# A change to a kernel

A Trainium2 kernel in Tile. Each change is traced through the code before it is run; then its result is given, and at the end why.

## The inputs

From the reference program:

~~~python
D_MODEL = 1024
BATCH = 1
SEQ = 512
DEPTH = 2
GRID_W = 64
CTX_LEN = 256
HEAD_DIM = 64
N_HEADS = D_MODEL // HEAD_DIM
HEADS_A = N_HEADS // 2
HEADS_B = N_HEADS - HEADS_A
GQA_GROUP = 4
KV_A = HEADS_A // GQA_GROUP
KV_B = HEADS_B // GQA_GROUP
WINDOW = 128
Q_BLOCK = 128
HEADS_C = D_MODEL // (2 * HEAD_DIM)
FFN_HIDDEN = ((8 * D_MODEL // 3 + 255) // 256) * 256
ROPE_THETA = 10000.0
EPS = 1e-6
NEG_INF = -1e30
N_EVEN = (DEPTH + 1) // 2
N_ODD = DEPTH // 2
EVEN_IN = (HEADS_A + 2 * KV_A + HEADS_B + 2 * KV_B) * HEAD_DIM
EVEN_OUT = (HEADS_A + HEADS_B) * HEAD_DIM
ODD_IN = 3 * 2 * HEADS_C * HEAD_DIM
ODD_OUT = HEADS_C * 2 * HEAD_DIM
kernel_name = "hybrid_dit_window_axial_diff_prefix"
_drawn_inputs = setup_inputs
def setup_inputs(seed: int = 0) -> dict:
    key = jax.random.key(seed)
    ks = jax.random.split(key, 26)
    f32 = jnp.float32
    def nrm(k, shape, s):
        return jax.random.normal(k, shape, f32) * s
    def gain(k, shape):
        return 1.0 + 0.02 * jax.random.normal(k, shape, f32)
    D, F, d = D_MODEL, FFN_HIDDEN, HEAD_DIM
    return {
        "x": nrm(ks[0], (BATCH, SEQ, D), 1.0),
        "c": nrm(ks[1], (BATCH, D), 1.0),
        "ctx": nrm(ks[2], (BATCH, CTX_LEN, D), 1.0),
        "c_ctx": nrm(ks[3], (D,), 1.0),
        "mod_w": nrm(ks[4], (DEPTH, D, 6 * D), 0.5 * D ** -0.5),
        "mod_b": nrm(ks[5], (DEPTH, 6 * D), 0.02),
        "norm_mix_w": gain(ks[6], (DEPTH, D)),
        "norm_ffn_w": gain(ks[7], (DEPTH, D)),
        "ev_w_in": nrm(ks[8], (N_EVEN, D, EVEN_IN), D ** -0.5),
        "ev_w_out": nrm(ks[9], (N_EVEN, EVEN_OUT, D), EVEN_OUT ** -0.5),
        "ev_qn_a": gain(ks[10], (N_EVEN, d)),
        "ev_kn_a": gain(ks[11], (N_EVEN, d)),
        "ev_qn_b": gain(ks[12], (N_EVEN, d)),
        "ev_kn_b": gain(ks[13], (N_EVEN, d)),
        "ev_sink_a": nrm(ks[14], (N_EVEN, HEADS_A), 0.5),
        "od_w_in": nrm(ks[15], (N_ODD, D, ODD_IN), D ** -0.5),
        "od_w_out": nrm(ks[16], (N_ODD, ODD_OUT, D), ODD_OUT ** -0.5),
        "od_qn": gain(ks[17], (N_ODD, d)),
        "od_kn": gain(ks[18], (N_ODD, d)),
        "od_lq1": nrm(ks[19], (N_ODD, d), 0.1),
        "od_lk1": nrm(ks[20], (N_ODD, d), 0.1),
        "od_lq2": nrm(ks[21], (N_ODD, d), 0.1),
        "od_lk2": nrm(ks[22], (N_ODD, d), 0.1),
        "od_subln": gain(ks[23], (N_ODD, 2 * d)),
        "ffn_w_in": nrm(ks[24], (DEPTH, D, 2 * F), D ** -0.5),
        "ffn_w_out": nrm(ks[25], (DEPTH, F, D), F ** -0.5),
    }
def setup_inputs(seed=0):
    import zlib
    import numpy as np
    out = dict(_drawn_inputs(seed))
    spreads = {}
    factors = {'norm_mix_w': 8.0,
     'norm_ffn_w': 6.625,
     'ev_qn_a': 8.0,
     'ev_kn_a': 8.0,
     'ev_qn_b': 8.0,
     'ev_kn_b': 8.0,
     'ev_sink_a': 8.0,
     'od_qn': 8.0,
     'od_kn': 8.0,
     'od_lq1': 8.0,
     'od_lk1': 8.0,
     'od_lq2': 37.516,
     'od_lk2': 8.0,
     'od_subln': 197.35}
    for name, (base, spread) in spreads.items():
        noise = np.random.default_rng([zlib.crc32(name.encode()), seed]).standard_normal(out[name].shape)
        drawn = base * np.exp(spread * noise) if base else spread * noise
        out[name] = __import__('jax').numpy.asarray(drawn.astype(out[name].dtype))
    for name, factor in factors.items():
        out[name] = (out[name] * factor).astype(out[name].dtype)
    return out
~~~

## The kernel

This version passes the check below. Parts that the changes do not touch are left out, as marked.

~~~python
import math
from contextlib import ExitStack, contextmanager
import numpy as np
import concourse.bass as bass
import concourse.tile as tile
from concourse import mybir
from concourse._compat import with_exitstack
F32 = mybir.dt.float32
F32R = mybir.dt.float32r
BF16 = mybir.dt.bfloat16
AF = mybir.ActivationFunctionType
ALU = mybir.AluOpType
AX = mybir.AxisListType
AP = bass.AP
P = 128
D = 1024
KT = D // P
SEQ = 512
CTX = 256
NT = (SEQ + CTX) // P
NTX = SEQ // P
TOK = SEQ + CTX
HD = 64
FFN = 2816
NF = FFN // P
# ... lines 26 to 29 left out
CTX_FIRST = (4, 5, 0, 1, 2, 3)
# ... lines 31 to 38 left out
    step, n = dims[-1]
# ... lines 40 to 46 left out
def backbone(es: ExitStack, tc: tile.TileContext, x, c, ctx, c_ctx, mod_w, mod_b, norm_mix_w, norm_ffn_w,
# ... lines 48 to 51 left out
    PSUM = bass.MemoryType.PSUM
    cp = es.enter_context(tc.tile_pool(name="cp", bufs=1))
    keep = es.enter_context(tc.tile_pool(name="keep", bufs=1))
    small = es.enter_context(tc.tile_pool(name="small", bufs=6))
    dram = es.enter_context(tc.tile_pool(name="dram", bufs=1, space=bass.MemoryType.DRAM))
    p_1 = es.enter_context(tc.tile_pool(name="p_1", bufs=1, space=PSUM))
    p_sc = None
    turn = {"acc": 0, "tr": 0, "sum": 0}
    def phase_pool(name, side="left", **kw):
        return tc.tile_pool(name=name, bufs=1, side=side, reuse_waits="tile", **kw)
    class Pool:
        def __init__(self, name, side="left", **kw):
            self.cm = phase_pool(name, side, **kw)
            self.pool = self.cm.__enter__()
        def close(self):
            self.cm.__exit__(None, None, None)
    def raw_tile(shape, name):
        return keep.tile(shape, F32, name=name, tag="raw", bufs=2)
    def acc_tile(name, n=512, one=None):
        if one is None:
            one = turn["acc"] = 1 - turn["acc"]
        return p_1.tile([P, 512], F32, name=name, tag=f"acc{one}")[:, :n]
    def z_tile(name, shape):
        return acc_tile(name).rearrange("p (k c) -> p k c", c=P)
    def tr_tile(name, shape, dt=F32, one=None):
        if one is None:
            one = turn["tr"] = 1 - turn["tr"]
        return p_1.tile(shape, dt, name=name, tag=f"tr{one}")
    @contextmanager
    def behind(*names):
        with ExitStack() as st:
            for name in names:
                if name in turn:
                    st.enter_context(tc.issue_after(turn[name].ins))
            yield
    def f32(ap):
        return ap.bitcast(F32)
# ... lines 89 to 91 left out
    rows = start.pool.tile([48, P], F32, name="rows")
# ... lines 93 to 106 left out
    nc.scalar.copy(maskb, mk)
    neghalf = cp.tile([P, 8], F32, name="neghalf")
    nc.gpsimd.memset(neghalf, -0.5)
    nc.scalar.activation(rows[0:16, :], rows[0:16, :], AF.Silu)
    pcol = tr_tile("pcol", [P, 48])
    nc.tensor.transpose(pcol, rows, ident[0:48, 0:48])
    cols = cp.tile([P, 48], F32, name="cols")
    nc.vector.tensor_copy(cols, pcol)
    pb = tr_tile("pb", [P, 96])
    nc.tensor.transpose(pb, brows, ident[0:96, 0:96])
    bcol = cp.tile([P, 2, 6, KT], F32, name="bcol")
    nc.vector.tensor_copy(bcol.rearrange("p l j k -> p (l j k)"), pb)
    s_pad = cp.tile([P, KT, 32], F32, name="s_pad")
    nc.gpsimd.memset(s_pad, 0.0)
    nc.vector.tensor_copy(s_pad[:, :, 0:2], cols[:, 0:16].rearrange("p (i k) -> p k i", i=2))
    sel2 = cst[:, C_S2:C_S2 + 2]
    def rsqrt(ss, n, inv, tag):
        r = small.tile([P, n], F32, name="rs_" + tag, tag="rs_" + tag)
        nc.gpsimd.tensor_scalar(r, ss, inv, EPS, ALU.mult, ALU.add)
        nc.gpsimd.tensor_tensor(r, r, neghalf[:, :n], ALU.pow)
# ... lines 127 to 133 stand in the diff
            wide.pool.tile([P, 1024], F32, name="mod", tag="sc", bufs=2)[:, :width]
        kp = KT // pieces
        for pc in range(pieces):
            w = new_tile([P, kp, width], "modw")
            nc.sync.dma_start(
                w, mod_w[l, pc * kp * P:(pc + 1) * kp * P, c0:c0 + width].rearrange("(j p) n -> p j n", p=P))
            for a in range(kp):
                k = pc * kp + a
                j = k % 4
                nc.tensor.matmul(ps[32 * j:32 * j + 32, :], s_pad[:, k, :], w[:, a, :],
# ... lines 144 to 196 stand in the diff
        if part in (1, 4):
            f = 0 if part == 1 else 1
            w0 = 16 + 16 * f + 8 * l
            nc.vector.scalar_tensor_tensor(aff[l][:, f, k0:k1, 0:streams], mc, 1.0,
                                           bc(cols[:, w0 + k0:w0 + k1], 2, streams), ALU.add, ALU.mult)
    gmem = {}
    def gate_mem(l, part, i, bank=None):
        ps = tr_tile("gps", [KT, P]) if bank is None else p_1.tile([KT, P], F32, name="gps", tag=bank)
        nc.tensor.transpose(ps, modc[l][:, part, :, i], ident)
        row = small.tile([KT, P], F32, name="grow", tag="grow", bufs=2)
        nc.vector.tensor_copy(row, ps)
        mem = gmem[l, part, i] = dram.tile([KT, P], F32, name="gmem", tag=f"gmem{l}{part}{i}")
        nc.sync.dma_start(mem, row)
    def gate_row(l, part, i, pool):
        if (l, part, i) not in gmem:
            gate_mem(l, part, i)
        g = pool.tile([P, D], F32, name=f"g{i}", tag=f"g{i}")
        with tc.issue_after(turn["load"].ins):
            nc.sync.dma_start(g, dram_rows(gmem[l, part, i].rearrange("k p -> (k p)")))
        return g
    hT = [[keep.tile([P, KT, SEQ], F32R, name=f"hT{j}", tag=f"hT{j}"), None] for j in range(2)]
    def ctx_room(shape, dtype, name):
        return [keep.tile(shape, dtype, name=f"{name}{j}", tag=f"hTc{j}") for j in range(2)]
    def open_ctx():
# ... lines 221 to 227 left out
    def norm_steps(t, xt, l, f, pool, tags=(("nh", 2), ("nhc", 2)), room=None, bank=tr_tile, to=None):
# ... lines 229 to 238 left out
        for g in range(2):
# ... lines 240 to 243 left out
            for k in range(4):
                kk = 4 * g + k
# ... lines 246 to 250 left out
            hi, lo = (to(j, g) if to else tile_T(j, t)[:, ks] for j in range(2))
# ... lines 252 to 257 left out
    def unit(pool, views, shape, bufs, name, sub=None, new_tile=raw_tile):
        raw = new_tile(shape, name + "r")
        for dst, src in views(raw):
            turn["load"] = nc.sync.dma_start(dst, src)
        p_hi, p_lo = pool if isinstance(pool, tuple) else (pool, pool)
        hi = p_hi.tile(shape, F32R, name=name + "h", tag="whi", bufs=bufs)
        lo = p_lo.tile(shape, F32R, name=name + "l", tag="wlo", bufs=bufs)
        nc.scalar.copy(hi, raw)
        (sub or nc.vector).tensor_sub(lo, raw, f32(hi))
        return hi, lo
# ... lines 268 to 331 left out
        parts = [p for p in ((0, 0, nq), (1, nq, nk)) if p[2]]
# ... lines 333 to 344 left out
    def project(ps, t, ws, c0, c1, ks=range(KT)):
# ... lines 346 to 352 left out
    def residual(xt, ps, g, n, pool=None, eng=nc.vector, rb=2):
        tmp = ps if pool is None else pool.tile([P, 512], F32, name="rtmp", tag="rtmp", bufs=rb)
# ... lines 355 to 357 left out
        hi = pool.tile(shape, F32R, name=tag + "h", tag=tag + "h", bufs=bufs)
        lo = pool.tile(shape, F32R, name=tag + "l", tag=tag + "l", bufs=bufs)
        turn[tag] = nc.scalar.copy(hi, src), nc.vector.tensor_sub(lo, src, f32(hi))
        return hi, lo
    def weights0(b, wp, sub, new_tile=raw_tile):
# ... lines 363 to 366 left out
            def views(raw, u=u):
                for c0, c1, s in ((0, 256, qc), (256, 320, kc), (320, 384, vc)):
                    yield raw[:, :, c0:c1], ev_w_in[0, u * 256:(u + 1) * 256, s:s + c1 - c0].rearrange(
                        "(j p) n -> p j n", p=P)
# ... lines 371 to 432 left out
        P4 = mp.tile([P, 4, TOK], F32, name="Pt", tag="Pt", bufs=2)
# ... lines 434 to 505 left out
            def views(raw, u=u):
                for j in range(3):
                    yield raw[:, :, j * P:(j + 1) * P], od_w_in[
                        0, u * 256:(u + 1) * 256, j * D + h * P:j * D + (h + 1) * P].rearrange(
                        "(j p) n -> p j n", p=P)
# ... lines 511 to 515 left out
        banks = {}
# ... lines 517 to 605 left out
        nc.scalar.activation(oc, av, AF.Copy, scale=rc[:, 0:1])
# ... lines 607 to 611 left out
    def out_units(wp, w_out, subs=(nc.gpsimd,), rooms=(raw_tile,)):
        ws = []
        for k in range(KT):
            def views(raw, k=k):
                yield raw, w_out[0, k * P:(k + 1) * P, :]
            ws.append(unit(wp, views, [P, D], 8, "wo", subs[k % len(subs)], rooms[k % len(rooms)]))
        return ws
    class OutProj:
# ... lines 620 to 623 left out
        def operand(self, t):
# ... lines 625 to 627 left out
            if self.l == 0:
                nc.scalar.copy(ohi, self.o_t[t])
                nc.gpsimd.tensor_sub(olo, self.o_t[t], f32(ohi))
                return
            for q in range(2):
                pt = tr_tile("opt", [P, 4, P])
                for k in range(4):
                    kk = 4 * q + k
                    nc.tensor.transpose(pt[:, k, :], self.o_t[t][:, kk * P:(kk + 1) * P], ident)
                nc.scalar.copy(ohi[:, 4 * q:4 * q + 4], pt)
                nc.vector.tensor_sub(olo[:, 4 * q:4 * q + 4], pt, f32(ohi[:, 4 * q:4 * q + 4]))
        def sums(self, t, bank=None, pool=None, add=nc.vector):
            ohi, olo = tile_T(0, t), tile_T(1, t)
            for n in range(2):
                ps = acc_tile("ops", one=bank)
                for k in range(KT):
                    a, b = (z[:, n * 512:(n + 1) * 512] for z in self.ws[k])
                    nc.tensor.matmul(ps, ohi[:, k, :], a, start=k == 0, stop=False)
                    nc.tensor.matmul(ps, ohi[:, k, :], b, start=False, stop=False)
                    nc.tensor.matmul(ps, olo[:, k, :], a, start=False, stop=k == KT - 1)
                residual(self.xs[t], ps, self.g[0 if t < NTX else 1], n, pool, add, 1)
# ... lines 649 to 661 stand in the diff
            i = QUARTERS.index(name) % 2
            if not i:
                wide.append(raw_tile([P, 2, 4, P], "wr"))
            return wide[-1][:, i]
        return first_raw
    def gate_up_blocks(l, N, H, order, first_raw, next_raw, ring, ahead, early, tmp, deep, hid, singles, z, after, done=None):
        raw, sums, ops, psum, tmps = {}, {}, {}, {}, {}
        def uses(f, p):
            return p[:2] if p in plain else PRODUCTS[p][0]
        plain = [w + th for w in QUARTERS for th in "12"]
        steps = [s for s in order if not callable(s)]
# ... lines 673 to 678 stand in the diff
                for name in QUARTERS:
                    c0 = loaded * P + (FFN if name[0] == "U" else 0)
                    u = int(name[1]) - 1
                    w = raw[loaded, name] = (first_raw if loaded == 0 else next_raw)(name)
                    turn["load"] = nc.sync.dma_start(
                        w, ffn_w_in[l, u * 512:(u + 1) * 512, c0:c0 + P].rearrange("(j p) n -> p j n", p=P))
                loaded += 1
        def source(n):
            if n >= len(need):
                return
            f, name = need[n]
            load(f)
# ... lines 691 to 695 left out
            else:
                w = tr_tile("ws", [P, 4, P])
                a, b, op = {"S1": ((f, "U1"), (f, "U2"), ALU.add), "S2": ((f, "S1"), (f, "G1"), ALU.subtract),
                            "S4": ((f, "G2"), (f, "S2"), ALU.subtract)}[name]
                nc.vector.tensor_tensor(w, raw[a], raw[b], op)
            raw[f, name] = w
        def operand(n):
            source(n + 1)
            if n < len(need):
                w = raw[need[n]]
                hi, lo = early[n] if n < len(early) else (
# ... lines 707 to 718 stand in the diff
                psum[f, i] = z("pz") if b == 2 else singles.pool.tile([P, 512], F32, name=f"p{b}", tag=f"p{b}", bufs=2)
            return psum[f, i]
        def product(f, p):
            whi, wlo = ops[f, uses(f, p)]
            if p in plain:
                b, th = f"B{p[1:]}", int(p[2]) - 1
                ps = bank(f, (int(p[0] == "U"), th))[:, :N]
                first, final = p[1] == "1", p[1] == "2"
            else:
                _, b, i = PRODUCTS[p]
                ps = bank(f, i)[:, :N]
                first, final = p in ("P1", "P2", "P5"), p in ("P2", "P3", "P4")
            for k in range(4):
                for q, (w, h) in enumerate(((whi, 0), (whi, 1), (wlo, 0))):
                    nc.tensor.matmul(ps, w[:, k, :], H[b][h][:, k, :], start=first and k == 0 and q == 0,
# ... lines 734 to 740 stand in the diff
                if (f, "cg") not in tmps:
                    tmps[f, "cg"] = tmp.tile([P, 2 * N], F32, name="cg", tag="cg", bufs=deep)
                return tmps[f, "cg"]
            if p == "P1":
                copied("s1")
            elif p == "P5":
                copied("s5")
            elif p == "P6":
                copied("s2")
            elif p in ("P2", "P3"):
                a, s = (0, "s1") if p == "P2" else (1, "s2")
                nc.vector.tensor_add(gates()[:, a * N:(a + 1) * N], ps, tmps[f, s])
                if p == "P3":
                    nc.scalar.activation(gates(), gates(), AF.Silu)
            elif p == "P7":
                tmps[f, "c2"] = bank(f, 0)[:, N:2 * N] if N <= 256 else small_tile()
                nc.vector.tensor_add(tmps[f, "c2"], ps, tmps[f, "s5"])
            elif p == "P4":
# ... lines 759 to 773 stand in the diff
            with behind(*((after,) if n >= len(early) else ())):
                operand(n)
            n += 1
        for s in order:
            if callable(s):
                s()
                continue
            product(*s)
            for _ in range(2 if i > 2 else 0):
# ... lines 783 to 821 stand in the diff
                nc.tensor.matmul(ps, hh, b, start=False, stop=False)
# ... lines 823 to 835 stand in the diff
                done(t, n)
    def way_out1(xs, hidr, pool, places_w, places_h):
        banks = [p_1.tile([P, 512], F32, name="dps", tag=tag) for tag in ("tr0", "tr1", "acc0", "acc1")]
        banks += [singles.pool.tile([P, 512], F32, name="dps", tag=tag, bufs=2) for tag in ("p0", "p0", "p1", "p1")]
        places = [(t, n) for t in range(NTX) for n in range(2)]
        held = 4
        ready = {}
        def ready_hid(f):
            def views(raw):
                yield raw, ffn_w_out[1, f * P:(f + 1) * P, :]
            if f < len(places_w):
                raw = raw_tile([P, D], "wdr")
                turn["load"] = nc.sync.dma_start(raw, ffn_w_out[1, f * P:(f + 1) * P, :])
                w, h = places_w[f], places_h[f]
                split_into(w, raw.rearrange("p (k c) -> p k c", k=4))
                split_into(h, hidr[f].rearrange("p (k c) -> p k c", k=2))
            else:
                w = [z.rearrange("p (k c) -> p k c", k=4) for z in unit(pool, views, [P, D], 5, "wd")]
                h = [pool.tile([P, 2, SEQ // 2], F32R, name=name, tag=name, bufs=5) for name in ("hdh", "hdl")]
                split_into(h, hidr[f].rearrange("p (k c) -> p k c", k=2))
            ready[f] = h, w
        def sums(f, i):
            (t, n), ps = places[i], banks[i]
            hh, hl = (z[:, t // 2, t % 2 * P:(t % 2 + 1) * P] for z in ready[f][0])
            a, b = (z[:, 2 * n:2 * n + 2, :] for z in ready[f][1])
            nc.tensor.matmul(ps, hh, a, start=f == 0, stop=False)
            nc.tensor.matmul(ps, hh, b, start=False, stop=False)
            nc.tensor.matmul(ps, hl, a, start=False, stop=f == NF - 1)
# ... lines 864 to 875 left out
    class Pairs:
# ... lines 877 to 884 left out
        def step(self):
# ... lines 886 to 907 left out
        return start.pool.tile(shape, F32, name=name, tag="mw", bufs=6)
    def start_mod(n):
        for part in range(2):
            mod_chunk(0, part, n, raw_tile if n == 3 and part == 0 else start_tile, start.pool, f"acc{part}", p_sc)
    p_sc = Pool("p_sc0", space=PSUM)
    wp = Pool("mw0", "right")
    xs = {t: load_x(t) for t in CTX_FIRST[:2]}
# ... lines 915 to 921 left out
        nc.scalar.activation(h, xs[t], AF.Square, accum_out=ss)
# ... lines 923 to 953 left out
    for _ in proj:
# ... lines 955 to 957 left out
    for b in range(4):
        order = CTX_FIRST if b < 3 else tuple(range(NT))
# ... lines 960 to 967 left out
        if b == 3:
# ... lines 969 to 971 left out
            wp = Pool("w0", "right")
            opa = Pool("opa", "right")
            xs = [None] * NT
# ... lines 975 to 977 left out
        for t in order:
            for hp in range(2):
# ... lines 980 to 985 left out
                if b == 3 and hp == 0 and t == 3:
                    room = [z[:, 0] for z in ctx_room([P, 1, KT, P], F32, "nroom")]
# ... lines 988 to 998 left out
                if proj:
                    with tc.high_priority(60):
                        next(proj)
            for _ in range(MODS0[b] if t % 2 or not proj else 0):
                if mods:
                    mod_chunk(*mods.pop(0), raw_tile, at.pool, "acc0")
        if b == 1:
            for i in range(2):
                gate_mem(0, 2, i)
# ... lines 1008 to 1011 left out
    for t in (4, 5):
        oproj.sums(t)
    odd.close()
    at.close()
    half = TOK // 2
    nh_tiles = half // P
    blk = Pool("blk0")
    rawh = Pool("rawh0")
# ... lines 1020 to 1026 stand in the diff
        h = wide[:, :D].rearrange("p (k c) -> p k c", c=P)
        c0 = (t - nh_tiles) * P
        norms[t] = norm_steps(t, xs[t], 0, 1, None, room=(h, [z[:, :, c0:c0 + P] for z in rh]),
                              bank=tr_tile if t < NT - 1 else z_tile, to=lambda j, g, c0=c0: b2[g][j][:, :, c0:c0 + P])
        with tc.high_priority(300):
            if t < NT - 1:
                for _ in norms[t]:
                    pass
            else:
                next(norms[t])
    opa.close()
    wp.close()
    p_sc.close()
    singles = Pool("singles0", space=PSUM)
    blkt = Pool("blkt0", "right")
# ... lines 1042 to 1058 stand in the diff
            split_into(H["T1"], t1)
            nc.vector.tensor_sub(b22, b22, t1)
            split_into(H["T2"], b22)
            split_into(H["T3"], b12)
    def last_difference():
        h21, l21 = (f32(z) for z in H["B21"])
        b22 = rh[1]
        with tc.high_priority(300):
            nc.vector.tensor_sub(b22, h21, b22)
            nc.vector.tensor_add(b22, b22, l21)
            split_into(H["T4"], b22)
        rawh.close()
# ... lines 1071 to 1119 stand in the diff
            def call():
                with tc.high_priority(300):
                    for _ in late_norms[t]:
                        pass
            return call
        def done0(t, n):
            if n == 0:
                return
            if t < NTX:
                nc.sync.dma_start(out[0, t * P:(t + 1) * P, :], xs[t])
            late_norms[t] = norm_steps(t, xs[t], 1, 0, out0.pool, (("nh", 2), ("nhc", 1)))
# ... lines 1131 to 1142 stand in the diff
                pass
# ... lines 1144 to 1154 stand in the diff
    subln = at.pool.tile([P, P], F32, name="subln")
    nc.sync.dma_start(subln, dram_rows(od_subln[0]))
    nc.vector.tensor_scalar(subln, subln, 1.0 - LAM_INIT, None, ALU.mult)
    nlam = neg_lambda(at.pool)
    states = [Pool(f"state{i}") for i in range(3)]
    state = [None] * 8
    late = []
    def stream():
        for h in range(8):
            proj = in_proj1(h, tabs, wp.pool, states[(7 - h) % 3].pool, wh, at.pool, late)
            state[h] = next(proj)
            yield from proj
    tiles = stream()
    emitted = 0
    def emit(n):
        nonlocal emitted
        while emitted < min(n, 8 * NT):
            next(tiles)
            emitted += 1
    emit(NT)
    o_t = [keep.tile([P, D], F32, name=f"o{t}", tag="xo", bufs=6) for t in range(NTX)]
    xs = [None] * NTX
    for h in range(8):
# ... lines 1178 to 1186 stand in the diff
                wp = Pool("w1", "right")
                opa = Pool("opa", "right")
                ws = out_units(wp.pool, od_w_out, (nc.gpsimd, nc.vector), (raw_tile, raw_tile, lambda shape, name:
                               opa.pool.tile(shape, F32, name=name, tag="wor", bufs=1)))
                oproj = OutProj(1, ws, o_t, xs, opa.pool)
            if h == 7 and 0 < t <= 3:
                oproj.operand(t - 1)
                with tc.high_priority(-1000):
                    oproj.sums(t - 1, 0, opa.pool, nc.gpsimd)
            emit((h + 1) * NT + 2 + (2, 3, 5, 6)[t])
    att.flush()
    for t in range(3, NTX):
        oproj.operand(t)
        oproj.sums(t)
    states[0].close()
    at.close()
    low = Pool("hid_low")
    hidr = {}
    def slot(name, pool, shape=(P, 4, SEQ), dtype=F32):
        return pool.pool.tile(list(shape), dtype, name=name, tag="hid", bufs=3)
    nc.scalar.activation(small.tile([P, 1], F32, name="nss", tag="nss"), neghalf[:, 0:1], AF.Silu)
    rh = [slot(f"rawh{kh}", low) for kh in range(2)]
    first = [slot("first0", low, (P, 4, 4, P), F32R)]
    nh = ctx_room([P, 2, KT, P], F32, "nroom")
    norms = []
    for t in range(NTX):
        norms.append(norm_steps(t, xs[t], 1, 1, None, room=(nh[t // 2][:, t % 2], [z[:, :, t * P:(t + 1) * P] for z in rh]),
                                bank=tr_tile if t < 3 else z_tile))
# ... lines 1215 to 1221 left out
    singles = Pool("singles1", space=PSUM)
    high = Pool("hid_high")
    first.append(slot("first1", high, (P, 4, 4, P), F32R))
    ring = Pool("ring1")
    hop = Pool("hop1")
    tmp = Pool("tmp1")
    half = SEQ // 2
# ... lines 1229 to 1235 left out
    H = {f"B{kh + 1}{th + 1}": [cut(z, kh, th) for z in whole] for kh in range(2) for th in range(2)}
    H |= {"T1": t1, "T2": [z[:, 0:4, :] for z in tc2], "T3": [z[:, 4:8, :] for z in tc2], "T4": H["B12"]}
    b11, b12, b21, b22 = (z[:, :, half * th:half * (th + 1)] for z in rh for th in range(2))
    def differences():
# ... lines 1240 to 1247 left out
    def last_difference():
# ... lines 1249 to 1254 left out
    early = [(z[:, 2 * j], z[:, 2 * j + 1]) for z in first for j in range(2)]
    first_raw = raw_quarters()
    def next_raw(name):
        return ring.pool.tile([P, 4, P], F32, name="wr", tag="wr", bufs=8)
# ... lines 1259 to 1307 left out
    arrays, args = {}, []
# ... lines 1309 to 1312 left out
    for i, (shape, dtype) in enumerate(_OUTS):
# ... lines 1314 to 1320 left out
~~~

## The check

Each version is built for the chip and then run in the instruction-level simulator with its race detector on. The run must end, and the outputs must be finite and agree with the reference within bounds. A version can fail by a data race, a semaphore race, a deadlock, NaN or inf, wrong values, a read of memory that it has not written, or a refusal by the build. The simulator fills memory that was never written with NaN and refuses most reads of bytes that still belong to an earlier tile. Tile gives a tile its slot at its first write; tiles of one tag take their slots in the order in which the code first writes them, while other ready work may be reordered; a deadlock over slots is found when the kernel is built.

## Change 1, to the kernel above

~~~diff
--- before.py
+++ after.py
@@ -127,7 +127,7 @@
         return r
     modc = [cp.tile([P, 6, KT, 2], F32, name=f"modc{l}") for l in range(2)]
     aff = [cp.tile([P, 2, KT, 2], F32, name=f"aff{l}") for l in range(2)]
-    def mod_chunk(l, part, n, new_tile, pool, bank, wide=None, room=("modr", 1)):
+    def mod_steps(l, part, n, new_tile, pool, bank, wide=None, room=("modr", 1)):
         width, pieces = 256, 2
         c0 = part * D + n * width
         ps = p_1.tile([P, width], F32, name="mod", tag=bank) if wide is None else \
@@ -144,53 +144,84 @@
                                  start=k < 4, stop=k >= 4, tile_position=(0, 32 * j))
         r = pool.tile([P, width], F32, name="modr", tag=room[0], bufs=room[1])
         nc.scalar.copy(r, ps)
+        yield
         nb = width // P
         k0, k1 = n * nb, (n + 1) * nb
         pc2 = p_1.tile([P, nb, 2], F32, name="modcol", tag=bank)
         for b in range(nb):
             nc.tensor.matmul(pc2[:, b, :], r[:, b * P:(b + 1) * P], sel2, start=True, stop=True)
         add_mod(l, part, k0, k1, pc2, 2)
-    def mods_by_pool(chunks, pool, bank=None):
+    def mod_chunk(*args, **kw):
+        for _ in mod_steps(*args, **kw):
+            pass
+    def mod_stream(groups, pool, bank):
         width = 256
+        pieces = [(g, c, pc) for g in groups for c in g for pc in range(2)]
+        accs, raws, full, rows = {}, [], [], []
         def bank_tile(name, shape):
-            return tr_tile(name, shape) if bank is None else p_1.tile(shape, F32, name=name, tag=bank)
-        all_accs = []
-        for l, part, n, streams in chunks:
-            c0 = part * D + n * width
-            accs = [pool.tile([P, width], F32, name="ma", tag="ma", bufs=4) for _ in range(streams)]
-            for pc in range(2):
-                w = pool.tile([P, 4, width], F32, name="modw", tag="mw", bufs=2)
-                nc.sync.dma_start(
-                    w, mod_w[l, pc * 4 * P:(pc + 1) * 4 * P, c0:c0 + width].rearrange("(j p) n -> p j n", p=P))
-                for i, acc in reversed(list(enumerate(accs))):
-                    pr = pool.tile([P, 4, width], F32, name="modp", tag="mp", bufs=1) if i else w
+            one = bank()
+            return tr_tile(name, shape) if one is None else p_1.tile(shape, F32, name=name, tag=one)
+        def load(g, c, pc):
+            l, part, n, streams = c
+            w = pool.tile([P, 4, width], F32, name="modw", tag="mw", bufs=3)
+            nc.sync.dma_start(w, mod_w[l, pc * 4 * P:(pc + 1) * 4 * P, part * D + n * width:
+                                       part * D + (n + 1) * width].rearrange("(j p) n -> p j n", p=P))
+            raws.append((g, c, pc, w))
+        def products(g, c, pc, w):
+            streams = c[3]
+            if not pc:
+                accs[c] = [pool.tile([P, width], F32, name="ma", tag="ma", bufs=6) for _ in range(streams)]
+            for i, acc in enumerate(accs[c]):
+                scale = [cols[:, 8 * i + 4 * pc + k:8 * i + 4 * pc + k + 1] for k in range(4)]
+                if i == 0 and (streams == 2 or c[2] % 2 == 0):
                     for k in range(4):
-                        kk = 8 * i + 4 * pc + k
-                        nc.scalar.activation(pr[:, k], w[:, k], AF.Copy, scale=cols[:, kk:kk + 1])
-                    nc.gpsimd.tensor_add(pr[:, 0:2], pr[:, 0:2], pr[:, 2:4])
-                    if pc == 0:
-                        nc.gpsimd.tensor_add(acc, pr[:, 0], pr[:, 1])
-                    else:
-                        nc.gpsimd.tensor_add(pr[:, 0], pr[:, 0], pr[:, 1])
-                        nc.gpsimd.tensor_add(acc, acc, pr[:, 0])
-            all_accs.extend(accs)
-        def finish():
+                        if pc or k:
+                            nc.vector.scalar_tensor_tensor(acc, w[:, k], scale[k], acc, ALU.mult, ALU.add)
+                        else:
+                            nc.vector.tensor_scalar(acc, w[:, k], scale[k], None, ALU.mult)
+                    continue
+                pr = pool.tile([P, 4, width], F32, name="modp", tag="mp", bufs=1)
+                for k in range(4):
+                    nc.scalar.activation(pr[:, k], w[:, k], AF.Copy, scale=scale[k])
+                nc.gpsimd.tensor_add(pr[:, 0:2], pr[:, 0:2], pr[:, 2:4])
+                if pc:
+                    nc.gpsimd.tensor_add(pr[:, 0], pr[:, 0], pr[:, 1])
+                    nc.gpsimd.tensor_add(acc, acc, pr[:, 0])
+                else:
+                    nc.gpsimd.tensor_add(acc, pr[:, 0], pr[:, 1])
+            if pc and c == g[-1]:
+                full.append(g)
+        def sums(g):
+            every = [acc for c in g for acc in accs.pop(c)]
+            m = len(every)
             ps = bank_tile("modrow", [P, width])
-            for j, acc in enumerate(all_accs):
+            for j, acc in enumerate(every):
                 nc.tensor.matmul(ps[32 * j:32 * j + 32, :], cst[:, C_ONE:C_ONE + 32], acc, start=True, stop=True,
                                  tile_position=(0, 32 * j))
-            m = len(all_accs)
-            r = all_accs[0]
+            r = every[-1]
             nc.scalar.copy(r[:32 * m], ps[:32 * m])
+            yield
             ps = bank_tile("modcol", [P, 2, m])
             for b in range(2):
                 nc.tensor.matmul(ps[:, b, :], r[:32 * m, b * P:(b + 1) * P], cst[:32 * m, C_S4:C_S4 + m],
                                  start=True, stop=True)
             i = 0
-            for l, part, n, streams in chunks:
+            for l, part, n, streams in g:
                 add_mod(l, part, 2 * n, 2 * n + 2, ps[:, :, i:i + streams], streams)
                 i += streams
-        return finish
+        while pieces or raws or full or rows:
+            if rows:
+                for _ in rows.pop():
+                    pass
+            if full:
+                rows.append(sums(full.pop()))
+                next(rows[0])
+            if len(raws) == 2 or not pieces and raws:
+                with behind("evac"):
+                    products(*raws.pop(0))
+            if pieces:
+                load(*pieces.pop(0))
+            yield
     def add_mod(l, part, k0, k1, ps, streams):
         mc = modc[l][:, part, k0:k1, 0:streams]
         nc.vector.tensor_tensor(mc, ps, bc(bcol[:, l, part, k0:k1], 2, streams), ALU.add)
@@ -649,13 +680,23 @@
     PRODUCTS = {"P1": ("G1", "B11", 0), "P2": ("G2", "B21", 2), "P3": ("S4", "B22", 1), "P4": ("U2", "T4", 0),
                 "P5": ("S1", "T1", 1), "P6": ("S2", "T2", 0), "P7": ("S3", "T3", 0)}
     QUARTERS = ("G1", "U1", "G2", "U2")
-    def block_order(first_half, second_half, hooks=None):
+    def block_order(first_half, second_half):
         order = [(0, w + "1") for w in QUARTERS] + [first_half, (1, "P1"), (1, "P2")]
         order += [(0, w + "2") for w in QUARTERS] + [second_half] + [(1, p) for p in ("P5", "P6", "P3", "P7")]
-        for f in range(2, NF):
-            order += [(f, "P1"), (f, "P5"), (f - 1, "P4")] + [(f, p) for p in ("P6", "P2", "P7", "P3")]
-            order += (hooks or {}).get(f, [])
+        return order + block_rest(2)
+    def block_rest(f0, hook=None, done=(1,)):
+        order = []
+        step = [hook] if hook else []
+        for f in range(f0, NF):
+            order += [(f, "P1"), (f, "P5")] + [(f - 1, "P4")] * (f - 1 in done or f > f0) + step
+            order += [(f, p) for p in (("P6", "P2", "P3", "P7") if f < NF - 1 else ("P6", "P2", "P7", "P3"))] + step
         return order + [(NF - 1, "P4")]
+    def block_order0(last_norm, differences, last_difference, hook):
+        order = []
+        for th, after in (("1", (last_norm, differences)), ("2", (None, last_difference))):
+            for f in range(2):
+                order += [(f, w + th) for w in QUARTERS] + [after[f]] * bool(after[f])
+        return order + block_rest(2, hook, ())
     def raw_quarters():
         wide = []
         def first_raw(name):
@@ -673,6 +714,7 @@
         last = {(f, uses(f, p)): i for i, (f, p) in enumerate(steps)}
         need = list(dict.fromkeys((f, uses(f, p)) for f, p in steps))
         loaded = 0
+        lows = set()
         def load(f):
             nonlocal loaded
             while loaded <= min(f, NF - 1):
@@ -707,12 +749,16 @@
                     ring.tile([P, 4, P], F32R, name=name, tag=name, bufs=ahead) for name in ("wbh", "wbl"))
                 nc.scalar.copy(hi, w)
                 ops[need[n]] = hi, lo
-            if n:
-                f, name = need[n - 1]
-                hi, lo = ops[need[n - 1]]
-                (nc.gpsimd if name == "G2" else nc.vector).tensor_sub(lo, raw[need[n - 1]], f32(hi))
-                if name == "U2":
-                    load(f + 2)
+            low(n - 1)
+        def low(n):
+            if n < 0 or n in lows:
+                return
+            lows.add(n)
+            f, name = need[n]
+            hi, lo = ops[need[n]]
+            (nc.gpsimd if name == "G2" else nc.vector).tensor_sub(lo, raw[need[n]], f32(hi))
+            if name == "U2":
+                load(f + 2)
         def bank(f, i):
             if (f, i) not in psum:
                 b = i if isinstance(i, int) else i[0]
@@ -734,7 +780,7 @@
                                      stop=final and k == 3 and q == 2, skip_group_check=True)
             def copied(tag):
                 c = tmps[f, tag] = tmp.tile([P, N], F32, name=tag, tag=tag, bufs=deep)
-                nc.scalar.copy(c, ps)
+                turn["evac"] = nc.scalar.copy(c, ps)
             def small_tile():
                 return tmp.tile([P, N], F32, name="c2", tag="c2", bufs=1)
             def gates():
@@ -759,15 +805,16 @@
                 if N <= 256:
                     nc.vector.tensor_mul(hid(f), gates(), bank(f, 0)[:, :2 * N])
                 else:
-                    nc.vector.tensor_mul(hid(f)[:, :N], gates()[:, :N], ps)
-                    nc.vector.tensor_mul(hid(f)[:, N:], gates()[:, N:], tmps[f, "c2"])
+                    for a, c in enumerate((ps, tmps[f, "c2"])):
+                        nc.vector.tensor_mul(hid(f, a), gates()[:, a * N:(a + 1) * N], c)
+                        done(f, a)
             elif p[:2] == "G2":
                 tmps[f, "sg"] = small_tile()
                 nc.scalar.activation(tmps[f, "sg"], ps, AF.Silu)
             elif p[:2] == "U2":
-                nc.vector.tensor_mul(hid(f)[:, th * N:(th + 1) * N], tmps[f, "sg"], ps)
-            if done and p in ("P4", "U22"):
-                done(f)
+                nc.vector.tensor_mul(hid(f, th) if done else hid(f)[:, th * N:(th + 1) * N], tmps[f, "sg"], ps)
+                if done:
+                    done(f, th)
         source(0)
         n = i = 0
         while n < len(QUARTERS) + 2:
@@ -783,39 +830,40 @@
                 if n <= len(need) and (n < len(early) + ahead or last[need[n - ahead]] <= i):
                     operand(n)
                     n += 1
+                else:
+                    low(min(n, len(need)) - 1)
             i += 1
     def split_into(to, src):
         hi, lo = to
         nc.scalar.copy(hi, src)
         nc.vector.tensor_sub(lo, src, f32(hi))
-    def way_out0(xs, hidm, pool, places_w, places_h, hooks, done):
+    def way_out0(xs, hidm, pool, places, raws, hook, hooks, done):
         held = 2
         g = [gate_row(0, 5, i, pool) for i in range(2)]
         for p, tiles in enumerate(((4, 5, 0), (1, 2, 3))):
-            banks = [singles.pool.tile([P, 512], F32, name="dps", tag=tag, bufs=2) for tag in ("p0", "p0", "p1", "p1")]
-            banks += [p_1.tile([P, 512], F32, name="dps", tag=tag) for tag in (("tr0", "tr1"), ("acc0", "acc1"))[p]]
-            places = [(t, n) for t in tiles for n in range(2)]
+            banks = [p_1.tile([P, 512], F32, name="dps", tag=tag) for tag in (("tr0", "tr1"), ("acc0", "acc1"))[p]]
+            banks += [singles.pool.tile([P, 512], F32, name="dps", tag=tag, bufs=2) for tag in ("p1", "p1", "p0", "p0")]
+            sums_of = [(t, n) for t in tiles for n in range(2)]
             ready = {}
-            raws = raw_tile([P, len(places_w), 3, P], "hr") if not p else None
             def ready_hid(f):
-                def views(raw):
-                    yield raw, ffn_w_out[0, f * P:(f + 1) * P, :]
-                early = not p and f < len(places_w)
-                raw = raws[:, f] if early else pool.tile([P, 3, P], F32, name="hr", tag="hr", bufs=3)
+                if not p and f < len(raws):
+                    raw = raws[f]
+                else:
+                    raw = pool.tile([P, 3, P], F32, name="hr", tag="hr", bufs=3)
                 for a, b, t in ((0, 2, 4), (2, 3, 0)) if not p else ((0, 3, 1),):
                     nc.sync.dma_start(raw[:, a:b], hidm[f][:, t * P:(t + b - a) * P].rearrange("p (t c) -> p t c", c=P))
-                if early:
-                    wr = raw_tile([P, D], "wdr")
-                    turn["load"] = nc.sync.dma_start(wr, ffn_w_out[0, f * P:(f + 1) * P, :])
-                    w, h = places_w[f], places_h[f]
-                    split_into(w, wr.rearrange("p (k c) -> p k c", k=4))
+                wr = raw_tile([P, D], "wdr")
+                turn["load"] = nc.sync.dma_start(wr, ffn_w_out[0, f * P:(f + 1) * P, :])
+                if p:
+                    w = [pool.tile([P, 4, 256], F32R, name=name, tag=name, bufs=3) for name in ("wdh", "wdl")]
+                    h = [pool.tile([P, 3, P], F32R, name=name, tag=name, bufs=3) for name in ("hdh", "hdl")]
                 else:
-                    w = [z.rearrange("p (k c) -> p k c", k=4) for z in unit(pool, views, [P, D], 3, "wd")]
-                    h = [pool.tile([P, 3, P], F32R, name=name, tag=name, bufs=3) for name in ("hdh", "hdl")]
+                    w, h = places[f % len(places)]
+                split_into(w, wr.rearrange("p (k c) -> p k c", k=4))
                 split_into(h, raw)
                 ready[f] = h, w
             def sums(f, i):
-                (t, n), ps = places[i], banks[i]
+                (t, n), ps = sums_of[i], banks[i]
                 hh, hl = (z[:, tiles.index(t)] for z in ready[f][0])
                 a, b = (z[:, 2 * n:2 * n + 2, :] for z in ready[f][1])
                 nc.tensor.matmul(ps, hh, a, start=f == 0, stop=False)
@@ -823,13 +871,14 @@
                 nc.tensor.matmul(ps, hl, a, start=False, stop=f == NF - 1)
             for f in range(NF - held):
                 ready_hid(f)
-                for i in range(len(places)):
+                for i in range(len(sums_of)):
                     sums(f, i)
+                hook(p, f)
                 for call in hooks.get((p, f), ()):
                     call()
             for f in range(NF - held, NF):
                 ready_hid(f)
-            for i, (t, n) in enumerate(places):
+            for i, (t, n) in enumerate(sums_of):
                 for f in range(NF - held, NF):
                     sums(f, i)
                 residual(xs[t], banks[i], g[0 if t < NTX else 1], n)
@@ -1020,7 +1069,6 @@
     b2 = [[blk.pool.tile([P, 4, half], F32R, name=f"b{kh + 1}2{j}") for j in range(2)] for kh in range(2)]
     rh = [rawh.pool.tile([P, 4, half], F32, name=f"rawh{kh}") for kh in range(2)]
     wide = rawh.pool.tile([P, 4 * half], F32, name="nhs")
-    first = rawh.pool.tile([P, 2, 4, P], F32R, name="first")
     nc.scalar.activation(small.tile([P, 1], F32, name="nss", tag="nss"), neghalf[:, 0:1], AF.Silu)
     norms = {}
     for t in range(nh_tiles, NT):
@@ -1042,17 +1090,19 @@
     ring = Pool("ring0", "right")
     tmp = Pool("tmp0", "right")
     t13 = [[blkt.pool.tile([P, 4, half], F32R, name=f"t{i}{j}") for j in range(2)] for i in (1, 3)]
-    t2 = [z.rearrange("p k c -> p (k c)")[:, :4 * half].rearrange("p (k c) -> p k c", c=half)
-          for z in ctx_room([P, KT, TOK - SEQ], F32R, "hTt")]
+    rows4 = [z.rearrange("p k c -> p (k c)") for z in ctx_room([P, KT, TOK - SEQ], F32R, "hTt")]
+    t2 = [z[:, :4 * half].rearrange("p (k c) -> p k c", c=half) for z in rows4]
     H = {f"B{kh + 1}1": [hT[j][0][:, 4 * kh:4 * kh + 4, 0:half] for j in range(2)] for kh in range(2)}
     H |= {"B12": b2[0], "B22": b2[1], "T1": t13[0], "T2": t2, "T3": t13[1], "T4": b2[0]}
     mods0 = []
+    def last_norm():
+        with tc.high_priority(300):
+            for _ in norms[NT - 1]:
+                pass
     def differences():
         t1 = wide.rearrange("p (k c) -> p k c", c=half)
         (h11, l11), (b12, b22) = (f32(z) for z in H["B11"]), rh
         with tc.high_priority(300):
-            for _ in norms[NT - 1]:
-                pass
             nc.vector.tensor_sub(t1, b12, h11)
             nc.gpsimd.tensor_sub(b12, b22, b12)
             nc.vector.tensor_sub(t1, t1, l11)
@@ -1071,49 +1121,41 @@
         mods0.append(Pool("mods0"))
     hidm = [dram.tile([P, TOK], F32, name=f"hidm{f}", tag=f"hidm{f}") for f in range(NF)]
     stage = {}
-    def hid_stage(f):
-        if f not in stage:
-            stage[f] = tmp.pool.tile([P, TOK], F32, name="hid", tag="hid", bufs=1)
-        return stage[f]
-    def hid_store(f):
-        nc.sync.dma_start(hidm[f], stage.pop(f))
+    def hid_stage(f, th):
+        stage[f, th] = tmp.pool.tile([P, half], F32, name="hid", tag="hid", bufs=2)
+        return stage[f, th]
+    def hid_store(f, th):
+        nc.sync.dma_start(hidm[f][:, th * half:(th + 1) * half], stage.pop((f, th)))
     def one_z(name):
         return acc_tile(name, one=0)
-    def mod_by_pe(n):
-        def call():
-            pool = mods0[0].pool
-            mod_chunk(0, 5, n, lambda shape, name: pool.tile(shape, F32, name=name, tag="mw", bufs=2), pool, "acc1",
-                      room=("ma", 4))
-            if n == 3:
-                for i in range(2):
-                    gate_mem(0, 5, i, "acc1")
-        return call
-    waiting = []
-    def mod_start(chunks, pool, bank):
-        return lambda: waiting.append(mods_by_pool(chunks, pool().pool, bank))
-    def mod_end(*parts):
-        def call():
-            waiting.pop(0)()
-            for part in parts:
-                gate_mem(1, part, 0, "acc1")
-        return call
+    parts = [(0, 5), (1, 0), (1, 1)]
+    groups = [[(l, part, n + a, 2) for a in range(2)] for l, part in parts for n in (0, 2)]
+    groups.append([(1, 2, n, 1) for n in range(4)])
+    streams = {}
+    def mod_hook():
+        if not streams:
+            streams[0] = mod_stream(groups, mods0[0].pool, lambda: "acc1")
+        if next(streams[0], True):
+            gate_hook(0)
+    gates = {0: [(0, 5, 0), (0, 5, 1), (1, 2, 0)], 1: [(1, 5, 0)]}
+    def gate_hook(p, bank="acc1"):
+        if gates[p]:
+            gate_mem(*gates[p].pop(0), bank)
     def next_raw0(name):
         return ring.pool.tile([P, 4, P], F32, name="wr", tag="wr", bufs=6)
-    rest = [(1, part, n, 2 if part < 2 else 1) for part in range(6) for n in range(4)]
-    groups = [rest[2 * i:2 * i + 2] for i in range(4)] + [rest[8 + 4 * i:12 + 4 * i] for i in range(4)]
-    hooks = {f: [mod_by_pe(f - 2)] for f in range(2, 6)}
-    for i, f in enumerate((6, 9, 12, 15, 18)):
-        hooks.setdefault(f, []).append(mod_start(groups[i], lambda: mods0[0], "acc1"))
-        hooks.setdefault(f + 2, []).append(mod_end(*((2,) if i == 4 else ())))
     with tc.manual_schedule(engines={mybir.EngineType.PE}):
-        gate_up_blocks(0, half, H, block_order(differences, last_difference, hooks), raw_quarters(), next_raw0, ring.pool, 6,
-                       [(first[:, 0], first[:, 1])], tmp.pool, 1, hid_stage, singles, one_z, "scaled4", hid_store)
+        early = [[z[0][:, 4 * a:4 * a + 4, half:] for z in hT] for a in range(2)]
+        gate_up_blocks(0, half, H, block_order0(last_norm, differences, last_difference, mod_hook), raw_quarters(),
+                       next_raw0, ring.pool, 6, early, tmp.pool, 1, hid_stage, singles, one_z, "scaled4", hid_store)
         tmp.close()
         ring.close()
         blkt.close()
         mods0[0].close()
         blk.close()
         out0 = Pool("out0")
+        wlo = Pool("wlo", "right")
+        whi = Pool("whi", "right")
+        wt = Pool("wt", "right")
         mods1 = Pool("mods1", "right")
         late_norms = {}
         def finish_norm(t):
@@ -1131,12 +1173,18 @@
             if t in (4, 5, 0):
                 with tc.high_priority(300):
                     next(late_norms[t])
-        hooks = {(0, 1): [mod_start(groups[5], lambda: mods1, "acc1")], (0, 6): [mod_end()],
-                 (0, 7): [mod_start(groups[6], lambda: mods1, "acc1")], (0, 12): [mod_end()],
-                 (0, 13): [mod_start(groups[7], lambda: mods1, "acc1")], (0, 19): [mod_end(5), mods1.close, open_ctx],
-                 (1, 2): [finish_norm(4)], (1, 3): [finish_norm(5)], (1, 4): [finish_norm(0)]}
-        way_out0(xs, hidm, out0.pool, [[z[:, :, 0:256] for z in H[b]] for b in ("B11", "B21")],
-                 [[z[:, j].rearrange("p (t c) -> p t c", c=P) for z in t2] for j in range(2)], hooks, done0)
+        rows = [[z[0][:, 2 * a:2 * a + 2, :].rearrange("p a (b c) -> p (a b) c", c=256) for z in hT] for a in range(4)]
+        places = [(rows[a], [z[:, a].rearrange("p (t c) -> p t c", c=P) for z in t2]) for a in range(4)]
+        raws = [f32(z)[:, 4 * half:5 * half].rearrange("p (t c) -> p t c", c=P) for z in rows4]
+        turn["pass"] = 0
+        streams[1] = mod_stream([[(1, part, n, 1) for n in range(4)] for part in (3, 4, 5)], mods1.pool,
+                                lambda: ("acc1", None)[turn["pass"]])
+        def mod_hook1(p, f):
+            turn["pass"] = p
+            if f % 10 not in (2, 5, 9) and next(streams[1], True):
+                gate_hook(1, None)
+        hooks = {(1, 0): [open_ctx], (1, 3): [finish_norm(4)], (1, 5): [finish_norm(5)], (1, 7): [finish_norm(0)]}
+        way_out0(xs, hidm, out0.pool, places, raws, mod_hook1, hooks, done0)
     with tc.high_priority(300):
         for t in (1, 2, 3):
             for _ in late_norms[t]:
@@ -1144,11 +1192,9 @@
     singles.close()
     p_sc = Pool("p_sc1", space=PSUM)
     fp = out0
-    wlo = Pool("wlo", "right")
+    mods1.close()
     wp = Pool("mw1", "right")
-    whi = Pool("whi", "right")
     wh = (whi.pool, wlo.pool)
-    wt = Pool("wt", "right")
     tabs = head_tables(wt.pool, od_qn[0], od_kn[0], 2, 2)
     fp.close()
     at = Pool("mix1")
@@ -1178,9 +1224,9 @@
         for t in range(NTX):
             att.push(attend1(h, t, state[h], o_t, nlam, subln, at.pool))
             if h == 7 and t == 0:
+                wp.close()
                 wt.close()
                 whi.close()
-                wp.close()
                 wlo.close()
                 states[2].close()
                 states[1].close()
~~~

### Trace

1. The hunks.
 - `mod_chunk` becomes a wrapper over the generator `mod_steps`.
 - `mods_by_pool` becomes `mod_stream`: tags ma 6, mw 3, mp 1, some products on the vector engine.
 - `block_order` is split, adding `block_rest` and `block_order0`; P3 moves before P7 except at f=21.
 - `low` separates the low operand half, and `turn["evac"]` is new.
 - Hidden stores become halves `[P, 384]`, two slots.
 - `way_out0` gets four places in hT/hTc, new bank order and hooks.
 - `first` leaves rawh and `early` moves to hT columns 384:512.
 - wlo, whi, wt open before mods1; wp opens last on the right and closes first.

2. `mod_steps`. The single yield stands after the copy of `ps`. `for _ in mod_steps(*args, **kw)` drains it, so every printed `mod_chunk` call still emits both matmul sets and `add_mod`.

3. `mod_stream`, first trips.
 - Calls 1 and 2 load pieces 1 and 2. Call 3 computes piece 1 and then loads piece 3. At most three raw tiles live, matching mw bufs=3.
 - A two-stream group has four pieces. Call 6 puts it in `full`, call 7 emits modrow and `copy(r)`, then allocates two accumulators of the next group: six live.
 - Call 8 emits modcol, freeing four before call 9 asks for two more.
 - Six slots suffice. For one-stream groups the count is lower.

4. Are the accumulators initialised? At pc=0, k=0 the vector path runs `tensor_scalar(acc, ...)` as a pure write; later terms add. The other path writes `acc` with `tensor_add(acc, pr[:, 0], pr[:, 1])` when pc=0. `w` is no longer modified, so stream order does not matter. Every group has four accumulators, hence m=4, and `ps[:32 * m]` covers 128 written partitions. `r = every[-1]` is overwritten only after the PSUM rows that used it exist, because the copy reads `ps`, which the matmuls write. The operands of GpSimd are all SBUF.

5. Hook counts in the gate phase. `block_rest(2, hook, ())` gives 20 trips and 40 calls. The pieces are 6·4+8=32. Call 34 computes piece 32, 35 emits modrow, 36 modcol, 37 to 39 exhaust the generator and emit gates (0,5,0), (0,5,1), (1,2,0). Call 40 finds an empty list. `gate_row(0, 5, i, pool)` therefore finds its memory. `mods0[0]` exists at the first call, since `last_difference` ends the second-half list before `block_rest`.

6. Hook counts in the way out. f runs 0..19 twice, and `f % 10 not in (2, 5, 9)` leaves 14 calls a pass, 28 in all. Pieces are 24: call 26 finishes products, 27 modrow, 28 modcol. Call 29 would emit gate (1,5,0), and it never comes. Is that gate then unwritten? `if (l, part, i) not in gmem: gate_mem(l, part, i)` makes it later, through `tr_tile`. Its part 5 data is complete after call 28.

7. Where the fallback lands matters. `way_out1` takes tr0, tr1, acc0, acc1 for sums. If its `gate_row` came after those banks' first writes and before the residuals, the transpose would wait for a bank whose release needs the gate: a slot cycle. If it precedes the first matmul, "gps" is written first and nothing blocks. The printed head of `way_out1` holds no `gate_row`; the deciding lines are left out. This remains a risk, not a finding.

8. Layer 0 start. The steps are f0 G1,U1,G2,U2, f1 the same, then the second half again, so eight operands must live: two early and six in the ring. Operand 8 reuses the slot of need[2], last used at step 10, and the guard `last[need[n - ahead]] <= i` waits for i=10. Its first use is step 16. Operand 7 gets hi at i=3; its low half would otherwise come with operand 8, after step 7 needs it. The `else: low(min(n, len(need)) - 1)` emits it at i=4. That closes a read of an unwritten low half, and `lows` prevents a repeated `load`.

9. Early bytes. `z[0][:, 4 * a:4 * a + 4, half:]` is columns 384:512, shape [128,4,128]. B11 and B21 use 0:384, and the tiles 3..5 go to b2. There is no overlap with live norms, and old readers belong to the same tile, so they are tracked.

10. Differences. `last_norm` runs after f0 first half, `differences` after f1 first half, both before B12/B22 are read. T4 aliases B12, and `last_difference` is emitted after f1's second-half products. Without P4 for f=1, `(f - 1 in done or f > f0)` is false at f=2; for layer 1, done=(1,) keeps it.

11. P3 before P7. P3 adds to P5's bank 1 and reads s2, written at P6. P7 adds to bank 0 after P6 and reads s5. Neither reads the other. The c2 tile ends at P4, which precedes the next f's P7; cg is first written at P2, also after that P4. S3's source lines are left out, but the printed S1, S2, S4 tr order is unchanged.

12. Hidden halves. P4 writes half 0 from `ps` and half 1 from c2, as the full tile did, and each goes to its own columns of `hidm`. Two slots hold 1536 bytes each, the former 3072.

13. Space around mods0: ma 6144 + mw 12288 + mp 4096 = 22528 bytes. The former rawh with `first` was 12288+6144+4096 = 22528 on the same base, so this peak fits. The way-out total includes wlo, whi and wt, whose buffer counts are left out, so it cannot be formed.

14. `way_out0` views. hT rows become [128,4,256] for four a values. The raws end at column 1920 of 2048. Pass 0 banks are tr0, tr1 and four singles, while the stream uses acc1. Pass 1 uses acc0/acc1, while stream and norms use tr. `turn["pass"]` changes at hook(1,0), and no modrow copy is outstanding across it because each bank tile is consumed in the same call. Could `open_ctx` at (1,0) clobber T2? All pass 0 sums precede it. `finish_norm(4)` at (1,3) is after it, and tile 0's write into hT at (1,7) follows pass 0's reads.

15. `behind("evac")` uses an instruction handle from P1/P5/P6 copies, already emitted, so its edge points backwards. Right-hand pools close mods1 first, then later wp, wt, whi, wlo, in stack order.

16. Weighing. No printed line gives a certain fault. The riskiest new access is the low half of operand 7, closed by `low(min(n, len(need)) - 1)`. The remaining doubts are the late (1,5,0) gate, a possible slot deadlock, and unseen way-out space. The forecast is a pass.

Verdict before the run: it passes the check (chance of passing: 71 in 100).

### Result

The version passed the check.

## Why change 1 passed

A near version read memory that it had not written, or went out of bounds:

~~~text
RuntimeError: Attempt to read data for sbuf tensor wbl_4999 (id: 715) accessed memory that's potentially conflicting with
  - woh_3867 (line 294, id: 605)
~~~

From that version to this one:

~~~diff
--- before.py
+++ after.py
@@ -715,4 +715,5 @@
         need = list(dict.fromkeys((f, uses(f, p)) for f, p in steps))
         loaded = 0
+        lows = set()
         def load(f):
             nonlocal loaded
@@ -749,10 +750,14 @@
                 nc.scalar.copy(hi, w)
                 ops[need[n]] = hi, lo
-            if n:
-                f, name = need[n - 1]
-                hi, lo = ops[need[n - 1]]
-                (nc.gpsimd if name == "G2" else nc.vector).tensor_sub(lo, raw[need[n - 1]], f32(hi))
-                if name == "U2":
-                    load(f + 2)
+            low(n - 1)
+        def low(n):
+            if n < 0 or n in lows:
+                return
+            lows.add(n)
+            f, name = need[n]
+            hi, lo = ops[need[n]]
+            (nc.gpsimd if name == "G2" else nc.vector).tensor_sub(lo, raw[need[n]], f32(hi))
+            if name == "U2":
+                load(f + 2)
         def bank(f, i):
             if (f, i) not in psum:
@@ -826,4 +831,6 @@
                     operand(n)
                     n += 1
+                else:
+                    low(min(n, len(need)) - 1)
             i += 1
     def split_into(to, src):
~~~

The new order most easily breaks at `need[7]`, U2 of f=1. `block_order0` makes the first eight steps use eight different operands. The prologue emits operands 0 to 5. At i=3 the loop emits `operand(6)` and `operand(7)`, which write the high half of `need[7]` but only the low half of `need[6]`.

`operand(8)` must wait for `last[need[2]]`, step 10, yet step 7 already multiplies by `wlo` of `need[7]`. At i=4 the refused guard takes `low(min(n, len(need)) - 1)`, which is `low(7)`, so the half is written three products early. `lows` stops a second write and a second `load`.

The near version lacks exactly this branch. Its low half came only inside `operand(8)`, at i=10, so step 7 read a `wbl` tile that nothing had yet written, over bytes last held by `woh_3867`. That `wbl_4999` is this tile is likely; the message does not name the operand.

The same low-half code stood in the passing kernel. There the old order needed `need[5]` at step 5, its low half emitted at i=3, and `need[6]` at step 10, emitted at i=7. The rule, that a tile must be written before it is read, comes from the stated check and the message.

On a chip. No chip run of this version is shown, and a pass in the simulator leaves that open.

The trace in hindsight. The forecast was right. Step 8 decided it: it found operand 7 with its high half at i=3, operand 8 held back until i=10, and the low half supplied at i=4, which is what the near version lacked. The recount agrees: 32 pieces and 40 calls, 24 pieces and 28 calls, 22528 bytes on both sides, column 1920 of 2048. Step 7 rested on left-out lines (where layer 1 calls `gate_row`), as did S3 in step 11 and the way-out space in step 13. The pass settles that the late (1,5,0) gate builds without a slot deadlock and that the space fits, for this simulator and build.

To carry over. When a reordering makes more operands distinct before any is reused, and one half of an operand is written by the call for the next operand, run the ring guard by hand and check that the last admitted operand gets its second half before its first product.
